# A change to a kernel

A Trainium2 kernel in Tile. Each change is traced through the code before it is run; then its result is given, and at the end why.

## The inputs

From the reference program:

~~~python
D_MODEL = 1024
BATCH = 1
SEQ = 256
DEPTH = 1
HEAD_DIM = 64
N_HEADS_FOX = 8
N_HEADS_MOBA = 8
FOX_WIDTH = N_HEADS_FOX * HEAD_DIM
MOBA_WIDTH = N_HEADS_MOBA * HEAD_DIM
MIX_WIDTH = FOX_WIDTH + MOBA_WIDTH
IN_WIDTH = 3 * FOX_WIDTH + 3 * MOBA_WIDTH + N_HEADS_FOX
Q_BLOCK = 128
MOBA_BLOCK = 256
MOBA_TOPK = 3
MOBA_Q_CHUNK = 64
NUM_BUCKETS = 32
MAX_DISTANCE = 128
N_EXPERTS = 32
TOP_K = 4
D_EXPERT = D_MODEL
SWIGLU_LIMIT = 7.0
SWIGLU_ALPHA = 1.702
EXPERT_ROW_BLOCK = 128
RMS_EPS = 1e-6
D_FF = 2816
F_GROUPS = 4
F_GROUP_CH = 128
F_WIDTH = F_GROUPS * F_GROUP_CH
DA_HEADS = 4
DA_HEAD_DIM = 64
DA_V_DIM = 2 * DA_HEAD_DIM
QK_WIDTH = DA_HEADS * 2 * DA_HEAD_DIM
V_WIDTH = DA_HEADS * DA_V_DIM
GATE_WIDTH = 2 * D_MODEL
IN_WIDTH_2 = F_WIDTH + 2 * QK_WIDTH + V_WIDTH + GATE_WIDTH
REL_BUCKETS = 32
REL_MAX_DIST = 128
NORM_EPS = 1e-6
SUBLN_EPS = 1e-5
_drawn_inputs = setup_inputs
def setup_inputs(seed=0):
    out = dict(first_inputs(seed))
    for name, value in second_inputs(seed + 1).items():
        if name != "x":
            out[name + "_2"] = value
    return out
def setup_inputs(seed=0):
    import zlib
    import numpy as np
    out = dict(_drawn_inputs(seed))
    spreads = {}
    factors = {'g_post_ffn': 3.39,
     'b_router': 2.841,
     'b_gate_up': 8.0,
     'b_down': 8.0,
     'ffn1_norm_2': 6.884,
     'mix_norm_2': 4.402,
     'lambda_q2_2': 37.52,
     'lambda_k2_2': 200.0,
     'subln_g_2': 179.325,
     'ffn2_norm_2': 29.562,
     'final_norm_2': 22.516,
     'rel_bias_2': 7.101,
     'lambda_k1_2': 4.118}
    for name, (base, spread) in spreads.items():
        noise = np.random.default_rng([zlib.crc32(name.encode()), seed]).standard_normal(out[name].shape)
        drawn = base * np.exp(spread * noise) if base else spread * noise
        out[name] = jnp.asarray(drawn.astype(out[name].dtype))
    for name, factor in factors.items():
        out[name] = (out[name] * factor).astype(out[name].dtype)
    return out
~~~

## The kernel

This version passes the check below. Parts that the changes do not touch are left out, as marked.

~~~python
import numpy as np
from contextlib import ExitStack
import concourse.bass as bass
import concourse.tile as tile
from concourse import mybir
import concourse._compat as _compat
def _quiet(msg, *args, **kwargs):
    pass
_compat.warn_once_per_call_stack = _quiet
_compat.log.warn_once_per_call_stack = _quiet
try:
    bass.log.warn_once_per_call_stack = _quiet
# ... lines 13 to 20 left out
OP = mybir.AluOpType
ET = mybir.EngineType
PSUM = bass.MemoryType.PSUM
AX = mybir.AxisListType
T, D, KD = 256, 1024, 8
NE, SL = 32, 64
# ... lines 27 to 39 left out
def _consts():
# ... lines 41 to 43 left out
    iota = np.tile(np.arange(64), 2)[None, :] + np.zeros((128, 1))
# ... lines 45 to 78 left out
def build(tc, A, out, dbg=None):
# ... lines 80 to 83 left out
    keep = ctx.enter_context(tc.tile_pool(name="keep", bufs=1))
# ... lines 85 to 101 left out
    ident, ones, iota, sel3 = c1[:, 0:128], c1[:, 128:256], c1[:, 256:384], c1[:, 384:416]
# ... lines 103 to 107 left out
    def add(key, src, cols=4096, parts=128):
        plan.append((key, src, cols, parts))
    for n, js in (("ada", (0,)), ("win", (0,)), ("ada", (1,)), ("win", (1,)), ("ada", (2, 3)), ("small", ()),
                  ("win", (2, 5)), ("bexp", ()), ("ada", (4,)), ("win", (3,)), ("ada", (5, 6)), ("win", (4,)),
                  ("ada", (7,)), ("wout", (0,)), ("ada", (8, 9)), ("wout", (1,)), ("ada", (10, 11))):
# ... lines 113 to 142 left out
    tiles = {}
# ... lines 144 to 147 left out
    def fill():
        while state["issued"] < len(plan):
            i = state["issued"]
            key, src, cols, parts = plan[i]
# ... lines 152 to 160 left out
            _, r, n = min(free)
# ... lines 162 to 176 left out
    def chunk(key):
        return tiles[index[key]]
    def release(key):
        i = index[key]
        tiles.pop(i)
        state["done"][i] = len(state["done"])
        fill()
    def split(pool, src, shape, tag, bufs, pattern=None):
# ... lines 185 to 247 left out
    pa = fa.enter_context(tc.tile_pool(name="pa", bufs=1, side="right"))
    fs = ExitStack()
    ps = fs.enter_context(tc.tile_pool(name="psa", bufs=2, space=PSUM))
# ... lines 251 to 253 left out
    pf8 = fh.enter_context(tc.tile_pool(name="pf8", bufs=1, side="right"))
# ... lines 255 to 259 left out
    oh = pa.tile([32, 384], F32, name="st", bufs=2)
# ... lines 261 to 321 left out
    def ada_sum(n, dst, b, row=None, tag="sc", bufs=2):
        row = ada_row.pop(0) if row is None else row
        pm = ps.tile([128, 2, 8], F32, name=tag, bufs=bufs)
        for i in range(2):
            nc.tensor.matmul(pm[:, i, 0:n], lhsT=row[:, 128 * i:128 * i + 128], rhs=sel4[:, 0:n], start=True,
                             stop=True, skip_group_check=True)
        nc.vector.tensor_add(dst, pm[:, :, 0:n], b)
    def sumsq_tile(pool, pst, src, k, n=KD, eng="act"):
        sq = pool.tile([128, T], F32, name="sq", bufs=3)
        nc.scalar.activation(sq, src, AF.Square)
        nc.tensor.matmul(pst, lhsT=ones, rhs=sq, start=(k == 0), stop=(k == n - 1), skip_group_check=True)
# ... lines 333 to 350 left out
    first = [ps.tile([128, 2, T], F32, name="vv", bufs=2) for _ in range(2)]
    first += [ps.tile([128, 2, T], F32, name="mm") for _ in range(2)]
    def first_products(n, k):
        wh, wl = ws.get()
        for j in range(4):
            s = slice(128 * j, 128 * j + 128)
# ... lines 357 to 371 left out
    def high(k):
        ht[k] = pa.tile([128, T], F32, name="sq", bufs=3)
        nc.scalar.activation(ht[k], xr[:, k], AF.Identity, bias=mod[:, k:k + 1], scale=gm[:, k:k + 1])
        nc.scalar.activation(hh[:, k], ht[k], AF.Copy)
# ... lines 376 to 399 left out
    def moba_table():
# ... lines 401 to 404 left out
        tb = pa.tile([8, 384], F32, name="st", bufs=2)
# ... lines 406 to 422 left out
    def proj_tile(st, p, bh, bl, kk=KD, ahead=True):
        for h in range(kk // 4):
            wh, wl = st.get()
            for i in range(4):
                k = 4 * h + i
                s = slice(128 * i, 128 * i + 128)
                mm3(p, wh[:, s], wl[:, s], bh[:, k], bl[:, k], k == 0, k == kk - 1)
            if ahead:
                st.ahead()
    def proj_tok(st, p, bh, bl, between=None):
        for k in range(KD):
            if between:
                between(k)
            wh, wl = st.get()
            for tt in range(2):
                s = slice(128 * tt, 128 * tt + 128)
                mm3(p[tt], bh[:, k, s], bl[:, k, s], wh, wl, k == 0, k == KD - 1)
            st.ahead()
        return p
    bg = keep.tile([128, 3072], BF, name="bg")
    def expert_bias(i):
        b = chunk(("bexp",)) if i < 8 else None
        s, r = zip(*((slice(384 * j, 384 * j + 384), rest[:, 384 * (j % 4):384 * (j % 4) + 384])
                     for j in (i, i - 1, i - 3)))
        if i < 8:
            nc.scalar.activation(bg[0:96, s[0]], b[0:96, s[0]], AF.Copy)
            nc.gpsimd.tensor_tensor(r[0][0:64], b[0:64, s[0]], bg[0:64, s[0]], op=OP.subtract)
        if 1 <= i < 9:
            nc.scalar.activation(bg[0:64, s[1]], r[1][0:64], AF.Copy)
# ... lines 452 to 454 left out
        if i == 7:
            release(("bexp",))
    def q_tile(n, j):
        p = ps.tile([128, T], F32, name="mm")
        proj_tile(ws, p, hh, hl)
        nc.scalar.activation(qT[n][:, j], p, AF.Copy, scale=0.125)
# ... lines 461 to 465 left out
    for j in range(2):
        nc.vector.tensor_copy(kT["a"][:, 2 * j:2 * j + 2], first[2 + j])
        nc.scalar.activation(qT["a"][:, 2 * j:2 * j + 2], first[j], AF.Copy, scale=0.125)
# ... lines 469 to 474 left out
    az = pa.tile([32, T], F32, name="sq", bufs=3)
# ... lines 476 to 479 left out
    nc.vector.scalar_tensor_tensor(az, z, -1.0, z, op0=OP.mult, op1=OP.max)
    nc.scalar.activation(az, az, AF.Exp, scale=-1.0)
    nc.vector.tensor_scalar(az, az, 1.0, None, op0=OP.add)
    nc.scalar.activation(az, az, AF.Ln)
    nc.vector.scalar_tensor_tensor(z, z, 0.0, az, op0=OP.min, op1=OP.subtract)
    def cum_of(hd):
        cum[hd] = pf8.tile([32, T], F32R, name="cumS", bufs=2)
        nc.scalar.activation(cum[hd], cum["A"], AF.Copy, scale=sel32[0:32, hd:hd + 1])
    def forget_a():
        p = ps.tile([128, 2, 32], F32, name="sc", bufs=2)
        for tt in range(2):
            nc.tensor.transpose(p[:, tt], z[:, 128 * tt:128 * tt + 128], ident[0:32, 0:32])
        nc.vector.tensor_copy(lfT, p)
    def forget_b():
        pc = ps.tile([32, T], F32, name="sc", bufs=2)
        for tt in range(2):
# ... lines 496 to 499 left out
        cum["A"] = pf8.tile([32, T], F32, name="z")
        nc.scalar.activation(hi, pc, AF.Copy)
        nc.vector.tensor_tensor(lo, pc, hi.bitcast(F32), op=OP.subtract)
        for i, o in ((0, cum["A"]), (3, cumB)):
# ... lines 504 to 514 left out
    for tt, p in enumerate(proj_tok(ws, [ps.tile([128, 512], F32, name="mm") for _ in range(2)], hh, hl, between)):
        nc.vector.tensor_copy(vt["a"][:, tt], p)
    PT = {}
    def head(h):
        return ("a", h) if h < 8 else ("b", h - 8)
    def scores(h):
# ... lines 521 to 529 left out
        for i, nk in enumerate((128, 256)):
            qs = slice(128 * i, 128 * i + 128)
            if fox:
                nc.tensor.matmul(p[:, i], lhsT=cs[:, qs], rhs=cumB, start=True, stop=False, skip_group_check=True)
            nc.tensor.matmul(p[:, i, 0:nk], lhsT=q[r0:r0 + 64, tl, qs], rhs=k[r0:r0 + 64, tl, 0:nk], start=not fox,
                             stop=True, skip_group_check=True)
# ... lines 536 to 551 left out
    def trans(h):
        s, _ = PT[h]
# ... lines 554 to 556 left out
        st_[h] = pa.tile([128, 384], F32, name="st", bufs=2)
        if h % 2 or h > 7:
            nc.scalar.activation(st_[h], pt, AF.Copy)
        else:
            nc.vector.tensor_copy(st_[h], pt)
    def pv(h):
        n, hd = head(h)
        _, sm = PT.pop(h)
        st = st_.pop(h)
# ... lines 566 to 569 left out
        o = slice(64 * (h % 2), 64 * (h % 2) + 64)
        v = vt[n][:, :, 64 * hd:64 * hd + 64]
        nc.tensor.matmul(pm_[:, 0, o], lhsT=st[:, 0:128], rhs=v[:, 0], start=True, stop=True, skip_group_check=True)
        nc.tensor.matmul(pm_[:, 1, o], lhsT=st[:, 128:256], rhs=v[:, 0], start=True, stop=False,
                         skip_group_check=True)
        nc.tensor.matmul(pm_[:, 1, o], lhsT=st[:, 256:384], rhs=v[:, 1], start=False, stop=True,
                         skip_group_check=True)
        for i in range(2):
            nc.vector.tensor_scalar(mx[:, i, o], pm_[:, i, o], sm[:, i:i + 1], None, op0=OP.mult)
    def mixT(j, tag="sc", bufs=2):
        _, mx = pmix.pop(j)
# ... lines 581 to 583 left out
        nc.scalar.activation(mh[:, j], pt, AF.Copy)
        nc.vector.tensor_tensor(ml[:, j], pt, mh[:, j].bitcast(F32), op=OP.subtract)
    proj_out("b")
    for h in range(8):
# ... lines 588 to 602 left out
        if h == 0:
            pvb = [ps.tile([128, 512], F32, name="vv", bufs=2) for _ in range(2)]
        if h < 2:
            for k in range(4 * h, 4 * h + 4):
# ... lines 607 to 609 left out
                for tt in range(2):
                    t_ = slice(128 * tt, 128 * tt + 128)
                    mm3(pvb[tt], hh[:, k, t_], hl[:, k, t_], wh, wl, k == 0, k == 7)
                ws.ahead()
        elif h < 4:
            q_tile("b", 2 * h - 3)
        elif h < 7:
# ... lines 617 to 637 left out
    def out_products(n):
        for _ in range(n):
# ... lines 640 to 643 left out
            s = slice(128 * tt, 128 * tt + 128)
# ... lines 645 to 660 left out
    def along(dst, col, tag="sc", bufs=2, cs=(0, 1)):
        for c in cs:
            p = ps.tile([128, 512], F32, name=tag, bufs=bufs)
            for i in range(4):
                nc.tensor.matmul(p[:, 128 * i:128 * i + 128], lhsT=col[:, 4 * c + i:4 * c + i + 1].to_broadcast(
                    [128, 128]), rhs=ident, start=True, stop=True, skip_group_check=True)
            if dst[0] is None or c and dst[1] is None:
                dst[c] = p
            elif len(dst) == 2:
                nc.scalar.activation(dst[c], p, AF.Copy)
            else:
                for i in range(2):
                    nc.scalar.activation(dst[2 * c + i], p[:, 256 * i:256 * i + 256], AF.Copy)
    def logits_rows(t, tag, bufs):
        p = ps.tile([128, T], F32, name=tag, bufs=bufs)[:, t]
        for i in range(2):
            for g in range(4):
                k = 4 * i + g
                nc.tensor.matmul(p[32 * g:32 * g + 32], lhsT=gain_["w"][:, k], rhs=xT[:, k, t], start=(i == 0),
                                 stop=(i == 1), skip_group_check=True)
        return p
    def logits_sum(dst, row):
        nc.tensor.matmul(dst, lhsT=row, rhs=sel3, start=True, stop=True, skip_group_check=True)
    for h in range(8, 17):
# ... lines 685 to 718 left out
        if h == 15:
            xt = pa.tile([128, 2, D], F32, name="qkb")
            nc.scalar.dma_start(xt, A["x"])
            lgk = keep.tile([128, KD, NE], F32, name="wr")
            xw = lgk[:, 4:6]
            p = logits_rows(slice(0, T), "sc", 2)
# ... lines 725 to 741 left out
    def ada_last(r, i):
        w = chunk(("ada", 10 + r))
        for g in range(4):
            k = 4 * i + g
            nc.tensor.matmul(pa_[32 * g:32 * g + 32], lhsT=cs32[:, k, 5 - r:37 - r], rhs=w[:, 512 * k:512 * k + 512],
                             start=(r + i == 0), stop=(r + i == 2), skip_group_check=True)
        if i:
            release(("ada", 10 + r))
# ... lines 750 to 767 left out
    def half(c):
        return slice(512 * c, 512 * c + 512)
# ... lines 770 to 779 left out
    def taken(tt, eng):
        for c in range(2):
            d, p = xT[:, 4 * c:4 * c + 4, 128 * tt:128 * tt + 128], flip.pop((tt, c))
            if eng[c] == "a":
                nc.scalar.activation(d, p, AF.Copy)
# ... lines 785 to 790 left out
    def gain_h2(tt):
        for i in range(4):
            s = slice(256 * i, 256 * i + 256)
            nc.gpsimd.tensor_mul(h2t[:, tt, s], xt[:, tt, s], gfb[i])
    gfb = [pa.tile([128, 256], F32, name="mix", bufs=4) for _ in range(4)]
    pl = ps.tile([128, 2, NE], F32, name="mix", bufs=1)
    posm = keep.tile([128, 2, NE], F32, name="posm")
    gate = keep.tile([128, 2, NE], F32, name="gate")
# ... lines 799 to 804 left out
    def logits_of(tt):
        t = slice(128 * tt, 128 * tt + 128)
# ... lines 807 to 849 left out
    rows = [pa.tile([128, 256], F32, name="sq", bufs=3) for _ in range(2)]
    for i in range(2):
        nc.scalar.activation(rows[i], pa_[:, 256 * i:256 * i + 256], AF.Copy)
    for tt in range(2):
# ... lines 854 to 858 left out
    for tt in range(2):
# ... lines 860 to 865 left out
    nc.tensor.matmul(pp[:, 0], lhsT=strict, rhs=mk[:, 0], start=True, stop=True, skip_group_check=True)
    nc.tensor.matmul(pp[:, 1], lhsT=ones, rhs=mk[:, 0], start=True, stop=False, skip_group_check=True)
    nc.tensor.matmul(pp[:, 1], lhsT=strict, rhs=mk[:, 1], start=False, stop=True, skip_group_check=True)
    pcnt = ps.tile([1, NE], F32, name="mm", bufs=2)
    for tt in range(2):
        nc.tensor.matmul(pcnt, lhsT=ones[:, 0:1], rhs=mk[:, tt], start=(tt == 0), stop=(tt == 1))
    m_, b_ = (t[:, 40:48].rearrange("p (j i) -> p i j", i=4) for t in (mod, b_ada))
    nc.vector.tensor_scalar(posm, mk, -BIG, BIG, op0=OP.mult, op1=OP.add)
    h2_rows(0)
    nc.vector.tensor_tensor(posm, posm, pp, op=OP.add)
    S0 = lgk[:, 4:8].rearrange("p (a b) e -> p a (b e)", a=2)
    for tt in range(2):
        nc.vector.tensor_scalar(S0[:, tt], iota[:, 0:SL], posm[:, tt, 0:1], None, op0=OP.is_equal)
# ... lines 879 to 886 left out
    for i in range(4):
        nc.tensor.matmul(pm[:, i], lhsT=rows[i // 2][:, 128 * (i % 2):128 * (i % 2) + 128], rhs=sel4[:, 0:2], start=True,
                         stop=True, skip_group_check=True)
    p = ps.tile([128, 4, 128], F32, name="pt", bufs=1)
    for tt in range(2):
        for k in range(KD):
            nc.tensor.matmul(p[:, k % 4, 64 * (k // 4):64 * (k // 4) + 64], lhsT=h2t[:, tt, 128 * k:128 * k + 128],
                             rhs=S0[:, tt], start=(tt + k == 0), stop=(tt == 1), skip_group_check=True)
    nc.vector.tensor_add(m_, pm, b_)
    nc.vector.tensor_mul(gtf, mod[:, 40:48], V("g_post_ffn"))
    dump("posm", posm)
# ... lines 898 to 901 left out
    xe = pe.tile([128, 4, 128], F32, name="xe", bufs=2)
    nc.scalar.activation(xe, p, AF.Copy)
    fs.close()
    ps = fm.enter_context(tc.tile_pool(name="pse", bufs=1, space=PSUM, reuse_waits="tile"))
    big = ExitStack()
    pacc = big.enter_context(tc.tile_pool(name="pacc", bufs=1, space=PSUM, side="right", reuse_waits="tile"))
    acc2 = [pacc.tile([128, 2, T], F32, name=f"acc{i}") for i in range(4)]
    acc = [acc2[k // 2][:, k % 2] for k in range(KD)]
    sel = pe.tile([128, NE], BF, name="sel")
    nc.vector.tensor_copy(sel, sel3)
    def onehot(e, S=None):
        made, S = S, pe.tile([128, 2, SL], F32, name="S", bufs=2) if S is None else S
        for tt in range(2):
            if made is None:
                nc.vector.tensor_scalar(S[:, tt], iota[:, 0:SL], posm[:, tt, e:e + 1], None, op0=OP.is_equal)
        return S
    def shifted(e, n):
# ... lines 919 to 927 stand in the diff
                                    gate[:, tt, e:e + 1], op0=OP.is_equal, op1=OP.mult)
        return S
    def slots(e, r):
        po = shifted(e, 32 + SL * r)
        S = pe.tile([128, 2, SL], F32, name="Sz", bufs=1)
        pair = pe.tile([128, 2, 128], F32, name="Sgz", bufs=1)
        for tt in range(2):
            nc.vector.tensor_scalar(S[:, tt], iota[:, 0:SL], po[:, tt:tt + 1], None, op0=OP.is_equal)
            nc.vector.tensor_scalar(pair[:, tt], iota, po[:, tt:tt + 1], gate[:, tt, e:e + 1], op0=OP.is_equal,
                                    op1=OP.mult)
        return S, pair
    def gather(S):
        p = ps.tile([128, 512], F32, name="rot", bufs=1)
        for tt in range(2):
            for h in range(2):
                nc.tensor.matmul(p[64 * h:64 * h + 64], lhsT=S[:, tt], rhs=h2t[:, tt, 512 * h:512 * h + 512],
                                 start=(tt == 0), stop=(tt == 1), skip_group_check=True)
        x = pe.tile([128, 512], F32, name="xg", bufs=1)
        nc.scalar.activation(x, p, AF.Copy)
# ... lines 947 to 957 stand in the diff
        w = pl8.tile([128, D], F32, name="wz", bufs=1)
        nc.sync.dma_start(w, src)
        return w
    def gate_up(e, x, p, ks):
        lse = sel[0:96, e:e + 1].to_broadcast([96, 32])
        for k in ks:
            w = chunk(("gu", e, max(k, 0) // 2)).rearrange("p (k f) -> p k f", k=2)
            for g in range(4):
                c = slice(512 * g, 512 * g + 512)
                if k < 0:
                    nc.tensor.matmul(p[32 * g:32 * g + 32], lhsT=lse, rhs=bg[0:96, c], start=True, stop=False,
                                     skip_group_check=True)
# ... lines 970 to 977 stand in the diff
        nc.scalar.activation(s, g, AF.Sigmoid, scale=1.702)
        nc.vector.tensor_scalar(l, p[64:128], 7.0, -7.0, op0=OP.min, op1=OP.max)
# ... lines 980 to 994 stand in the diff
                             stop=False, skip_group_check=True)
        for c in range(2):
            w = chunk(("dn", e, c)).rearrange("p (k f) -> p k f", k=4)
            for j in range(4):
                for g in range(4):
# ... lines 1000 to 1013 stand in the diff
        for tt in range(2):
            nc.vector.tensor_scalar(S[:, tt, 0:32], iota[:, 0:32], po[:, tt:tt + 1], None, op0=OP.is_equal)
        p = ps.tile([128, 2, T], F32, name="rot", bufs=1)
        for tt in range(2):
            for g in range(4):
                nc.tensor.matmul(p[32 * g:32 * g + 32, 0], lhsT=S[:, tt, 0:32], rhs=h2t[:, tt, T * g:T * g + T],
                                 start=(tt == 0), stop=(tt == 1), skip_group_check=True)
        x = pe.tile([128, T], F32, name="SgTz", bufs=1)
        nc.scalar.activation(x, p[:, 0], AF.Copy)
# ... lines 1023 to 1053 stand in the diff
            nc.tensor.transpose(p[:, j], a[:, 128 * j:128 * j + 128], ident)
# ... lines 1055 to 1065 stand in the diff
                                     start=True, stop=False, skip_group_check=True)
                else:
# ... lines 1068 to 1077 stand in the diff
                                 rhs=s[64 * o:64 * o + 64, :], start=False, stop=False, skip_group_check=True)
    bias2 = keep2.tile([128, 4, 2, T], F32, name="bias2")
    bscr = {}
    def buckets():
        pk = pl8.tile([128, T], I32, name="pk")
        pq = pl8.tile([128, 2], I32, name="pq")
        nc.gpsimd.dma_start(pk, bass.AP(tensor=A["pos"].tensor, offset=A["pos"].offset, ap=[[0, 128], [1, T]]))
        nc.gpsimd.dma_start(pq, A["pos"].rearrange("(a p) -> p a", p=128))
        bscr["b"] = bucket = pl8.tile([128, 2, T], BF, name="bucket")
        def hl(t, shape, nm):
            parts = []
            for i, (op, by) in enumerate(((OP.arith_shift_right, 12), (OP.bitwise_and, 4095))):
                ti = pl8.tile([128, 512], I32, name="aTz")[:, 0:shape[1]]
                nc.vector.tensor_scalar(ti, t, by, None, op0=op)
                if nm == "pk":
                    tf = pl8.tile([128, 512], F32, name=("yr", "wz")[i], bufs=1)[:, 0:T]
                else:
                    tf = pl8.tile(shape, F32, name=nm + str(i))
                nc.vector.tensor_copy(tf, ti)
                parts.append(tf)
            hi, lo = parts
# ... lines 1099 to 1101 left out
        rel = pl8.tile([128, 2, T], F32, name="rel", bufs=1)
        for a in range(2):
            r1 = pl8.tile([128, 512], F32, name="aTz")[:, 0:T]
# ... lines 1105 to 1107 left out
        n = pl8.tile([128, 2, T], F32, name="nrel")
# ... lines 1109 to 1114 left out
    def bias_step(b):
        m = pl8.tile([128, 2, T], U8, name="bm", bufs=1)
        nc.vector.tensor_scalar(m, bscr["b"], float(b), None, op0=OP.is_equal)
# ... lines 1118 to 1127 left out
    def ffn_pieces(n):
        gu_, dn_ = [], []
        for t in range(NFF):
            gu_.append([((n, "gu", t // 2), lambda c, t=t, i=i, h=h: c.rearrange("p (k n) -> p k n", k=KD)[
                :, 4 * h:4 * h + 4, 256 * i + 128 * (t % 2):256 * i + 128 * (t % 2) + 128],
                t % 2 == 1 and i == 1 and h == 1) for i in range(2) for h in range(2)])
            dn_.append([((n, "dn", t // 4), lambda c, t=t, h=h: c[:, 1024 * (t % 4) + 512 * h:
# ... lines 1135 to 1144 left out
        pieces += cols(("win2", j))
    for j in range(KD):
        pieces += [cols(("wf",), 4, KD)[j], cols(("wa",), 4, KD)[j]]
    pieces += by_half(cols(("wout2", 0))) + cols(("wout2", 1)) + ffn_pieces("ffn2")
    def gates():
        for tt in range(2):
            nc.scalar.activation(gate[:, tt], lg[:, tt], AF.Exp, bias=nm2[:, tt:tt + 1])
            nc.vector.scalar_tensor_tensor(gate[:, tt], gate[:, tt], 1.0, mk[:, tt], op0=OP.mult, op1=OP.mult,
                                           accum_out=gs[:, tt:tt + 1])
        nc.vector.reciprocal(gs, gs)
        for tt in range(2):
            nc.vector.tensor_scalar(gate[:, tt], gate[:, tt], gs[:, tt:tt + 1], None, op0=OP.mult)
        dump("gate", gate)
    gates()
# ... lines 1159 to 1165 stand in the diff
            close_ring()
            pl8 = fm.enter_context(tc.tile_pool(name="pl8", bufs=1, side="right", reuse_waits="tile"))
            buckets()
        if e == NE - 1:
            close_ring()
# ... lines 1171 to 1211 stand in the diff
        for _ in range(2):
            if steps and e >= 2:
                steps.pop(0)()
    full = [ET.PE, ET.Activation, ET.DVE, ET.SP]
    why = "a count of at most 256 tokens"
    v = nc.values_load(cnt[0:1, NE:NE + 1], engines=full, min_val=0, max_val=T, skip_runtime_bounds_check_because=why)
    with tc.If(v > 32 + SL):
        for e in range(NE):
            v = nc.values_load(cnt[0:1, e:e + 1], engines=full, min_val=0, max_val=T,
                               skip_runtime_bounds_check_because=why)
            with ExitStack() as st:
# ... lines 1223 to 1235 stand in the diff
            nc.scalar.activation(sq, acc2[k // 2], AF.Square)
            if 1 < k < KD - 1:
                nc.vector.tensor_add(sq, sq, sums)
            if k < KD - 1:
                sums = sq
    for n, q in enumerate((sums, sq)):
        for i in range(2):
            nc.tensor.matmul(pss, lhsT=ones, rhs=q[:, i], start=(n + i == 0), stop=(n + i == 2),
                             skip_group_check=True)
    ws.ahead(1)
    ws.ahead(2, nc.gpsimd)
    rs_y = keep.tile([128, KD, T], F32, name="bias8")[:, 0]
    v = pe.tile([128, 512], F32, name="xg", bufs=1)[:, 0:T]
    nc.vector.tensor_scalar(v, pss, 1.0 / D, 1e-6, op0=OP.mult, op1=OP.add)
# ... lines 1250 to 1256 left out
    pg = fb.enter_context(tc.tile_pool(name="pg", bufs=1, space=PSUM, reuse_waits="tile"))
    def begin(xh, xl, g, make_x, add, third):
        p = []
        pss = pg.tile([128, T], F32, name="ss", bufs=1)
        w = []
        sums = []
        def products(k):
            if k == 0:
                p[:] = [pg.tile([128, 2, T], F32, name="gu", bufs=3) for _ in range(2)]
            if k % 4 == 0:
                w[:] = [ws.get() for _ in range(4)]
            s = slice(128 * (k % 4), 128 * (k % 4) + 128)
# ... lines 1269 to 1271 left out
        def high(k):
            nc.scalar.activation(xh[:, k], xT[:, k], AF.Copy, scale=V(g, k))
        def low(*ks):
            for k in ks:
# ... lines 1276 to 1283 left out
        def sum_of(sq, start, stop):
            for i in range(2):
                nc.tensor.matmul(pss, lhsT=ones, rhs=sq[:, i], start=start and i == 0, stop=stop and i == 1,
                                 skip_group_check=True)
# ... lines 1288 to 1308 left out
        else:
            for k in range(KD + 2):
# ... lines 1311 to 1319 left out
                elif 3 < k < KD:
                    low(k - 2)
                elif k == KD:
# ... lines 1323 to 1334 left out
    def ffn(n, g, make_x, add):
# ... lines 1336 to 1347 left out
        def gu(t):
            p = pg.tile([128, 2, T], F32, name="gu", bufs=3)
# ... lines 1350 to 1359 left out
        def dn(ts):
            for h in range(2):
                w = [ws.get() for _ in ts]
                if len(ts) > 1 and h == 1:
                    ws.ahead(4)
                for i in range(4):
                    j = 4 * h + i
                    c = slice(128 * i, 128 * i + 128)
# ... lines 1368 to 1374 left out
        for t in range(2, NFF):
            gu(t)
            dn([t - 2])
        dn([NFF - 2, NFF - 1])
        fx.close()
        return pd
    def mixer(make_x):
        fx = ExitStack()
        pmx = fx.enter_context(tc.tile_pool(name="pmx", bufs=1, side="right", reuse_waits="tile"))
# ... lines 1384 to 1391 left out
        nc.gpsimd.dma_start(lam, A["lam"])
        nc.gpsimd.dma_start(dft, A["dft"])
        held = [rings[1]["pool"].tile([128, 4096], F32, name=f"ring{i}") for i in range(2)]
# ... lines 1395 to 1399 left out
        def pt(evac):
            p = pg.tile([128, 2, T], F32, name="gu", bufs=3)[:, 0]
            proj_tile(ws, p, xh, xl)
            evac(p)
        def ptok(dst):
            p = [pg.tile([128, 512], F32, name="gu", bufs=3) for _ in range(2)]
            for tt, p in enumerate(proj_tok(ws, p, xh, xl)):
                nc.scalar.activation(dst[:, tt], p, AF.Copy, scale=rt[:, tt:tt + 1])
        att = {}
        def sc2(h, qt):
            pr = []
            sm = pmx.tile([128, 2], F32, name="sm2", bufs=3)
            nm = pmx.tile([128, 2], F32, name="nm2", bufs=3)
            pps = [ps_.tile([128, T], F32, name="sc", bufs=2) for _ in range(2)]
# ... lines 1414 to 1416 left out
            for m in range(2):
# ... lines 1418 to 1421 left out
                pr.append(s)
            nc.vector.reciprocal(sm, sm)
            nc.vector.tensor_mul(sm[:, 1:2], sm[:, 1:2], nlam)
            nc.vector.tensor_scalar(pr[0], pr[0], sm[:, 0:1], None, op0=OP.mult)
            nc.vector.scalar_tensor_tensor(pr[0], pr[1], sm[:, 1:2], pr[0], op0=OP.mult, op1=OP.add)
            att[h, qt] = pr[0]
        o8 = keep.tile([128, KD, T], F32R, name="bias8")
        oh, ol = o8[:, 0:4], o8[:, 4:8]
        at_, o_ = {}, {}
        def pa(h):
            p = ps_.tile([128, 2, T], F32, name="at", bufs=1)
# ... lines 1433 to 1436 left out
            at_[h] = pmx.tile([128, 2, T], F32, name="atT", bufs=2)
            nc.scalar.activation(at_[h], p, AF.Copy)
        def pb(h):
            at = at_.pop(h)
            po = ps_.tile([128, T], F32, name="ot", bufs=1)
            for kt in range(2):
                nc.tensor.matmul(po, lhsT=v2[:, kt, 128 * h:128 * h + 128], rhs=at[:, kt], start=(kt == 0),
                                 stop=(kt == 1), skip_group_check=True)
# ... lines 1445 to 1449 left out
        def pc(h):
            o, sq = o_.pop(h)
            po = pg.tile([128, T], F32, name="ss", bufs=1)
            nc.tensor.matmul(po, lhsT=ones, rhs=sq, start=True, stop=True, skip_group_check=True)
            ro = rstd_of(pmx, po, 128, 1e-5)
            nc.vector.tensor_mul(o, o, ro)
            nc.scalar.activation(oh[:, h], o, AF.Copy)
# ... lines 1457 to 1459 left out
        def fa(g):
            c = dft
            p = ps_.tile([128, 2, T], F32, name="at", bufs=1)
            for i in range(2):
                for tt in range(2):
                    nc.tensor.matmul(p[:, i], lhsT=u2[:, tt, 128 * g:128 * g + 128],
                                     rhs=c[:, 512 * i + T * tt:512 * i + T * tt + T], start=(tt == 0),
                                     stop=(tt == 1), skip_group_check=True)
            at_[g] = pmx.tile([128, 2, T], F32, name="atT", bufs=2)
            nc.scalar.activation(at_[g], p, AF.Copy)
        def fb(g):
            c, v = dft, at_.pop(g)
            po = ps_.tile([128, T], F32, name="ot", bufs=1)
            for i in range(2):
                nc.tensor.matmul(po, lhsT=c[:, 1024 + 128 * i:1152 + 128 * i], rhs=v[:, i], start=(i == 0),
                                 stop=(i == 1), skip_group_check=True)
            nc.scalar.activation(yh[:, g], po, AF.Copy)
# ... lines 1477 to 1479 left out
        def gate(j):
# ... lines 1481 to 1501 left out
        prt = ps_.tile([128, 2, T], F32, name="at", bufs=1)
        for tt in range(2):
# ... lines 1504 to 1514 left out
        for j in range(16):
            for f, *a in steps[j]:
                f(*a)
            gate(j)
# ... lines 1519 to 1526 left out
        def split_merged(nt):
            m = ms[nt]
            nc.scalar.activation(gh[:, nt], m[:, 0], AF.Copy)
            nc.gpsimd.tensor_tensor(gl[:, nt], m[:, 0], gh[:, nt].bitcast(F32), op=OP.subtract)
        for nt in range(KD):
            p = pg.tile([128, 2, T], F32, name="gu", bufs=3)
# ... lines 1533 to 1553 left out
    def out_proj(k):
        def second_half(t):
            wh, wl = ws.get()
            for i in range(4):
                s = slice(128 * i, 128 * i + 128)
                mm3(po[t], wh[:, s], wl[:, s], gh[:, 4 + i], gl[:, 4 + i], False, i == 3)
            ws.ahead()
        if k == 0:
            pp = [pg.tile([128, 2, T], F32, name="gu", bufs=3) for _ in range(2)]
            for t in range(4):
                po[t] = pp[t // 2][:, t % 2]
                wh, wl = ws.get()
                for i in range(4):
                    s = slice(128 * i, 128 * i + 128)
# ... lines 1568 to 1575 left out
        elif 1 < k < 6:
            po[k + 2] = pg.tile([128, 2, T], F32, name="gu", bufs=3)[:, 0]
            proj_tile(ws, po[k + 2], gh, gl, KD, k < 5)
        elif k == 6:
# ... lines 1580 to 1585 left out
    for k in range(KD):
        half_down(pd, k)
        if k % 2:
            sq = xsq[:, k - 1:k + 1]
            nc.scalar.activation(sq, xT[:, k - 1:k + 1], AF.Square)
            if k < KD - 1:
                nc.scalar.activation(xg[:, k], xT[:, k], AF.Copy, scale=V("final_norm_2", k))
# ... lines 1593 to 1595 left out
    pss = pg.tile([128, T], F32, name="ss", bufs=1)
    for n, sq in enumerate(sums):
        for i in range(2):
            nc.tensor.matmul(pss, lhsT=ones, rhs=sq[:, i], start=(n + i == 0), stop=(n + i == len(sums)),
                             skip_group_check=True)
# ... lines 1601 to 1606 left out
    for c in (slice(0, 1), slice(1, 3), slice(3, 5), slice(5, 8)):
# ... lines 1608 to 1622 left out
def _layout(inp):
# ... lines 1624 to 1654 left out
    a["w_gate_up"] = np.ascontiguousarray(f["w_gate_up"][0])
    a["w_down"] = np.ascontiguousarray(f["w_down"][0])
# ... lines 1657 to 1680 left out
~~~

## The check

Each version is built for the chip and then run in the instruction-level simulator with its race detector on. The run must end, and the outputs must be finite and agree with the reference within bounds. A version can fail by a data race, a semaphore race, a deadlock, NaN or inf, wrong values, a read of memory that it has not written, or a refusal by the build. The simulator fills memory that was never written with NaN and refuses most reads of bytes that still belong to an earlier tile. Tile gives a tile its slot at its first write; tiles of one tag take their slots in the order in which the code first writes them, while other ready work may be reordered; a deadlock over slots is found when the kernel is built.

## Change 1, to the kernel above

~~~diff
--- before.py
+++ after.py
@@ -919,9 +919,15 @@
         po = pe.tile([128, 2], F32, name="poz", bufs=2)
         nc.vector.tensor_scalar(po, posm[:, :, e], float(-n), None, op0=OP.add)
         return po
-    def gated(e, b):
+    def new(name):
+        return pe.tile([128, 4, 128], F32, name=name) if name == "aT" else pe.tile([128, 512], F32, name=name)
+    def gated2(e, S):
+        for tt in range(2):
+            nc.vector.tensor_scalar(S[:, tt], iota, posm[:, tt, e:e + 1], gate[:, tt, e:e + 1], op0=OP.is_equal,
+                                    op1=OP.mult)
+        return S
+    def gated(e, b, S):
         po = shifted(e, 32 * b) if b else posm[:, :, e]
-        S = pe.tile([128, 2, 128], F32, name="Sgz" if b else "Sg", bufs=1 if b else 2)
         for tt in range(2):
             nc.vector.tensor_scalar(S[:, tt].rearrange("p (g s) -> p g s", g=4),
                                     iota[:, None, 0:32].to_broadcast([128, 4, 32]), po[:, tt:tt + 1],
@@ -947,11 +953,10 @@
         return x
     def gatherT(x, r=0):
         return turn4(x, pl8.tile([128, 4, 128], F32, name="xez") if r else pe.tile([128, 4, 128], F32, name="xe", bufs=2))
-    def sgT(Sg, r=0):
+    def sgT(Sg, s):
         p = ps.tile([128, T], F32, name="rot", bufs=1)
         for tt in range(2):
             nc.tensor.transpose(p[:, 128 * tt:128 * tt + 128], Sg[:, tt], ident)
-        s = pe.tile([128, T], F32, name="SgT" + ("z" if r else ""), bufs=1 if r else 2)
         nc.scalar.activation(s, p, AF.Copy)
         return s
     def again(src):
@@ -970,8 +975,8 @@
                 else:
                     nc.tensor.matmul(p[32 * g:32 * g + 32], lhsT=x(k), rhs=w[:, k % 2, c], start=False,
                                      stop=(k == KD - 1), skip_group_check=True)
-    def act(p, z=""):
-        l = pe.tile([64, 512], F32, name="lq" + z)
+    def act(p, l):
+        l = l[0:64]
         g = pe.tile([128, 512], F32, name="glu", bufs=1)[0:64]
         nc.vector.tensor_scalar(g, p[0:64], 7.0, None, op0=OP.min)
         s = pe.tile([128, 512], F32, name="sig", bufs=1)[0:64]
@@ -980,15 +985,15 @@
         nc.vector.scalar_tensor_tensor(l, l, 1.0, g, op0=OP.add, op1=OP.mult)
         nc.vector.tensor_mul(l, l, s)
         return l
-    def actT(l, z=""):
+    def actT(l, at):
         p = ps.tile([128, 4, 64], F32, name="rot", bufs=1)
         for j in range(4):
             nc.tensor.transpose(p[:, j], l[:, 128 * j:128 * j + 128], ident[0:64, 0:64])
-        at = pe.tile([128, 4, 64], F32, name="aT" + z)
+        at = at[:, 0:2].rearrange("p a b -> p (a b)").rearrange("p (j s) -> p j s", j=4)
         nc.scalar.activation(at, p, AF.Copy)
         return at
-    def down(e, at, z=""):
-        p = ps.tile([128, 512], F32, name="h", bufs=3)[:, 0:T]
+    def down(e, at, p, y):
+        p, y = p[:, 0:T], y[:, 0:T]
         lse = sel[0:96, e:e + 1].to_broadcast([96, 32])
         for g in range(4):
             nc.tensor.matmul(p[32 * g:32 * g + 32], lhsT=lse, rhs=bg[0:96, 2048 + T * g:2048 + T * g + T], start=True,
@@ -1000,14 +1005,13 @@
                     nc.tensor.matmul(p[32 * g:32 * g + 32], lhsT=at[:, j, 32 * c:32 * c + 32],
                                      rhs=w[:, j, T * g:T * g + T], start=False, stop=(c == 1 and j == 3),
                                      skip_group_check=True)
-        y = pe.tile([128, T], F32, name="y" + z, bufs=1 if z else 2)
         nc.scalar.activation(y, p, AF.Copy)
         return y
-    def combine(y, s, stop=False, ks=range(KD)):
-        for k in ks:
+    def combine(y, s):
+        for k in range(KD):
             g, i = k // 2, k % 2
             nc.tensor.matmul(acc[k], lhsT=y[32 * g:32 * g + 32, 128 * i:128 * i + 128], rhs=s[32 * g:32 * g + 32, :],
-                             start=False, stop=stop, skip_group_check=True)
+                             start=False, stop=False, skip_group_check=True)
     def gather_z(e):
         po = shifted(e, 64)
         S = pe.tile([128, 2, SL], F32, name="Sz", bufs=1)
@@ -1023,31 +1027,33 @@
         for c in range(2):
             nc.tensor.transpose(p[:, 1, 128 * c:128 * c + 128], x[:, 128 * c:128 * c + 128], ident)
         nc.scalar.activation(xz, p[:, 1], AF.Copy)
-    def round_gate_up(e, xe):
-        pg = ps.tile([128, 512], F32, name="h", bufs=3)
-        pl_ = ps.tile([128, 512], F32, name="h", bufs=3)
+    def gate_up2(e, x, pg, pl_, ks, again_=False):
         lse = sel[0:96, e:e + 1].to_broadcast([96, SL])
-        for k in range(-1, KD):
+        for k in ks:
+            w = None if again_ else chunk(("gu", e, max(k, 0) // 2)).rearrange("p (k f) -> p k f", k=2)
             for i, p in enumerate((pg, pl_)):
-                wk = None if k < 0 else again(A["w_gate_up"][e, 128 * k:128 * k + 128, 1024 * i:1024 * i + 1024])
+                if k >= 0:
+                    wk = again(A["w_gate_up"][e, 128 * k:128 * k + 128, 1024 * i:1024 * i + 1024]) if again_ else \
+                        w[:, k % 2, 1024 * i:1024 * i + 1024]
                 for hf in range(2):
                     if k < 0:
                         c = 1024 * i + 512 * hf
                         nc.tensor.matmul(p[64 * hf:64 * hf + 64], lhsT=lse, rhs=bg[0:96, c:c + 512], start=True,
                                          stop=False, skip_group_check=True)
                     else:
-                        nc.tensor.matmul(p[64 * hf:64 * hf + 64], lhsT=xe[:, k % 4, 64 * (k // 4):64 * (k // 4) + 64],
+                        nc.tensor.matmul(p[64 * hf:64 * hf + 64], lhsT=x[:, k % 4, 64 * (k // 4):64 * (k // 4) + 64],
                                          rhs=wk[:, 512 * hf:512 * hf + 512], start=False, stop=(k == KD - 1),
                                          skip_group_check=True)
+    def act2(pg, pl_, l, at):
         g = pe.tile([128, 512], F32, name="glu", bufs=1)
         nc.vector.tensor_scalar(g, pg, 7.0, None, op0=OP.min)
         s = pe.tile([128, 512], F32, name="sig", bufs=1)
         nc.scalar.activation(s, g, AF.Sigmoid, scale=1.702)
-        nc.vector.tensor_mul(s, g, s)
-        l = pl8.tile([128, 512], F32, name="yr")
         nc.vector.tensor_scalar(l, pl_, 7.0, -7.0, op0=OP.min, op1=OP.max)
-        nc.vector.scalar_tensor_tensor(l, l, 1.0, s, op0=OP.add, op1=OP.mult)
-        return turn4(l, pl8.tile([128, 512], F32, name="aTz")[:, :].rearrange("p (a b) -> p a b", a=4))
+        nc.vector.scalar_tensor_tensor(l, l, 1.0, g, op0=OP.add, op1=OP.mult)
+        for c in (slice(0, 256), slice(256, 512)):
+            nc.vector.tensor_mul(l[:, c], l[:, c], s[:, c])
+        return turn4(l, at)
     def turn4(a, t):
         p = ps.tile([128, 4, 128], F32, name="rot", bufs=1)
         for j in range(4):
@@ -1055,11 +1061,13 @@
         for j in (0, 2):
             nc.scalar.activation(t[:, j:j + 2], p[:, j:j + 2], AF.Copy)
         return t
-    def round_down(e, at):
-        py = ps.tile([128, 512], F32, name="h", bufs=3)
+    def down2(e, at, py, y, again_=False):
         lse = sel[0:96, e:e + 1].to_broadcast([96, SL])
         for k in range(-1, KD):
-            wk = None if k < 0 else again(A["w_down"][e, 128 * k:128 * k + 128, :])
+            if again_ and k >= 0:
+                wk = again(A["w_down"][e, 128 * k:128 * k + 128, :])
+            elif k >= 0:
+                wk = chunk(("dn", e, k // 4)).rearrange("p (k f) -> p k f", k=4)[:, k % 4]
             for o in range(2):
                 if k < 0:
                     nc.tensor.matmul(py[64 * o:64 * o + 64], lhsT=lse, rhs=bg[0:96, 2048 + 512 * o:2560 + 512 * o],
@@ -1068,10 +1076,10 @@
                     nc.tensor.matmul(py[64 * o:64 * o + 64], lhsT=at[:, k % 4, 64 * (k // 4):64 * (k // 4) + 64],
                                      rhs=wk[:, 512 * o:512 * o + 512], start=False, stop=(k == KD - 1),
                                      skip_group_check=True)
-        y = pl8.tile([128, 512], F32, name="yr")
-        nc.scalar.activation(y, py, AF.Copy)
+        nc.scalar.activation(y[:, 0:256], py[:, 0:256], AF.Copy)
+        nc.vector.tensor_copy(y[:, 256:512], py[:, 256:512])
         return y
-    def round_combine(y, s):
+    def combine2(y, s):
         for dd in range(4):
             for o in range(2):
                 nc.tensor.matmul(acc[4 * o + dd], lhsT=y[64 * o:64 * o + 64, 128 * dd:128 * dd + 128],
@@ -1159,7 +1167,6 @@
     for i in range(4):
         nc.vector.memset(acc2[i], 0.0)
     onehot(0, S0)
-    pend = None
     fw = ExitStack()
     for e in range(NE):
         if e == 2:
@@ -1171,41 +1178,51 @@
             close_ring()
             pws = fw.enter_context(tc.tile_pool(name="pws", bufs=1, reuse_waits="tile"))
             ws = Stream(pws, pieces, 8)
-        Sg = gated(e, 0)
         S = onehot(e + 1) if e + 1 < NE else None
         v = nc.values_load(cnt[0:1, e:e + 1], engines=[ET.PE, ET.Activation, ET.DVE], min_val=0, max_val=T,
                            skip_runtime_bounds_check_because="a count of at most 256 tokens")
         xz = pe.tile([128, T], F32, name="xz")
         p0, p1, p2 = (ps.tile([128, 512], F32, name="h", bufs=3) for _ in range(3))
-        for j in range(4):
-            ks = range(-1 if j == 0 else 2 * j, 2 * j + 2)
-            gate_up(e, lambda k: xe[:, k % 4, 64 * (k // 4):64 * (k // 4) + 32], p0, ks)
-            with tc.If(v > 32):
-                gate_up(e, lambda k: xe[:, k % 4, 64 * (k // 4) + 32:64 * (k // 4) + 64], p1, ks)
+        parts = ((0,), (1,), (2,), (3,)) if e < 3 else ((0, 1), (2, 3))
+        for js in parts:
+            ks = range(-1 if js[0] == 0 else 2 * js[0], 2 * js[-1] + 2)
+            with tc.If(v > 32) as big_:
+                gate_up2(e, xe, p0, p1, ks)
                 with tc.If(v > SL):
-                    if j == 0:
+                    if js[0] == 0:
                         gather_z(e)
                     gate_up(e, lambda k: xz[:, 128 * (k % 2) + 32 * (k // 2):128 * (k % 2) + 32 * (k // 2) + 32], p2, ks)
-            release(("gu", e, j))
-            if j == 0 and S is not None:
+            with big_.Else():
+                gate_up(e, lambda k: xe[:, k % 4, 64 * (k // 4):64 * (k // 4) + 32], p0, ks)
+            for j in js:
+                release(("gu", e, j))
+            if js[-1] == 1 and S is not None:
                 x = gather(S)
-            if j == 1 and S is not None:
-                xn = gatherT(x)
-            if j == 2:
-                st = sgT(Sg)
-        l = act(p0)
-        if pend is not None:
-            combine(*pend)
-        y = down(e, actT(l))
-        pend = (y, st)
-        with tc.If(v > 32):
-            lz = act(p1, "z")
-            sz = sgT(gated(e, 1), 1)
-            combine(down(e, actT(lz, "z"), "z"), sz)
+        if S is not None:
+            xn = gatherT(x)
+        st = pe.tile([128, T], F32, name="SgT")
+        at, l, y = new("aT"), new("lin"), new("y")
+        Sg = pe.tile([128, 2, 128], F32, name="Sg")
+        with tc.If(v > 32) as big_:
+            sgT(gated2(e, Sg), st)
+            act2(p0, p1, l, at)
+        with big_.Else():
+            sgT(gated(e, 0, Sg), st)
+            actT(act(p0, l), at)
+        d = ps.tile([128, 512], F32, name="h", bufs=3)
+        with tc.If(v > 32) as big_:
+            down2(e, at, d, y)
+            combine2(y, st)
             with tc.If(v > SL):
-                lz = act(p2, "z")
-                sz = sgT(gated(e, 2), 1)
-                combine(down(e, actT(lz, "z"), "z"), sz)
+                az = new("aT")
+                actT(act(p2, new("lin")), az)
+                yz = new("y")
+                down(e, az, ps.tile([128, 512], F32, name="h", bufs=3), yz)
+                combine(yz, sgT(gated(e, 2, pe.tile([128, 2, 128], F32, name="Sgz")),
+                                pe.tile([128, T], F32, name="SgTz")))
+        with big_.Else():
+            down(e, at, d, y)
+            combine(y, st)
         for j in range(2):
             release(("dn", e, j))
         xe = xn
@@ -1223,13 +1240,16 @@
                 for r in range(1, 4):
                     st.enter_context(tc.If(v > 32 + SL * r))
                     S, Sz = slots(e, r)
-                    az = round_gate_up(e, gatherT(gather(S), r))
-                    round_combine(round_down(e, az), sgT(Sz, r))
+                    xr_ = gatherT(gather(S), r)
+                    pr = [ps.tile([128, 512], F32, name="h", bufs=3) for _ in range(2)]
+                    gate_up2(e, xr_, *pr, range(-1, KD), True)
+                    at_ = act2(*pr, new("lin"), new("aT"))
+                    combine2(down2(e, at_, ps.tile([128, 512], F32, name="h", bufs=3), new("y"), True),
+                             sgT(Sz, pe.tile([128, T], F32, name="SgTz")))
     nc.scalar.preload_act_table_set(LNEXP)
     pss = ps.tile([128, T], F32, name="rot", bufs=1)
     sums = []
     for k in range(KD):
-        combine(*pend, True, (k,))
         if k % 2:
             sq = pe.tile([128, 512], F32, name=("sig", "xe", "xe", "glu")[k // 2], bufs=1 + (1 < k < 6))[
                 :, :].rearrange("p (i t) -> p i t", i=2)
~~~

### Trace

1. Hunks in order.
 - `new(name)` makes `aT` [128,4,128] or a [128,512] tile in pool `pe`. `gated2` and `gated` now fill a caller's tile.
 - `sgT`, `act`, `actT`, `down` take destination tiles. `actT` writes a view over `at[:, 0:2]`.
 - `combine` loses `stop` and `ks`.
 - `round_gate_up`, `round_down`, `round_combine` become `gate_up2`/`act2`, `down2`, `combine2`, fed by ring chunks or by `again`.
 - `pend` goes away.
 - The expert loop now has three `If`/`Else` pairs sharing `st`, `at`, `l`, `y`, `Sg`, `d`.
 - The tail rounds use the new helpers. The last `combine(*pend, True, (k,))` is gone.

2. PSUM banks. `acc0` to `acc3` are [128,2,256] fp32, 2 KiB each, so 4 banks; `h` has bufs=3 and `rot` bufs=1, so 8 banks in all. Per expert `h` serves `p0, p1, p2, d` and, past 64 tokens, a fifth tile. `p0` and `p1` have their last readers in the second `If`/`Else`, before `d` is first written. So `d` takes one of their slots and the fifth tile the other, while `p2` keeps its slot until `act(p2, ...)`. Three slots suffice.

3. Wide path, count above 32. `gate_up2` writes `p[64*hf:64*hf+64]`: 64 slots per feature half, 512 fp32 columns, one bank. k=-1 is the bias with `start=True`, and k=7 has `stop=True`. For `k=5`, `xe[:, 1, 64:128]` matches the layout `gather` and `turn4` produce. `w[:, k % 2, 1024*i:1024*i+1024]` fits the 2048 columns of a gate/up row. The two bias groups share a bank but sit at partitions 0-63 and 64-127, different quadrants, so by the Trainium skill's PSUM page one `first_mm` does not clear the other's written bits.

4. `act2` leaves `l` whole, and `turn4` fills all four `t[:, j]`. `down2` reads `at[:, k % 4, 64*(k//4):...]`, the same layout. `gated2` compares the position with `iota`, which is 0..63 twice, so `sgT` yields rows 64*o+s. `combine2` pairs `y[64*o:64*o+64]` with `s[64*o:64*o+64]`. Values agree on this path.

5. Removal of `pend`: each expert now adds into `acc` itself before the next begins, so the last expert is not lost. Dropping `stop=True` costs nothing on the chip, since the PSUM page says `last_mm` behaves like flags 0.

6. Lifetimes under the new sharing, tag `y`. `y = new("y")` is made outside the branches. In the `If`: `down2(e, at, d, y)` then `combine2(y, st)`. Then, nested in the same `If`: `yz = new("y")`, first written by `down(e, az, ..., yz)`. After that, in the `Else`: `down(e, at, d, y)` and `combine(y, st)`. Is the outer `y` released before `yz` is written? A tile's release depends on all its accessors, and two of the outer `y`'s accessors are traced in the `Else`, behind `yz`.

7. Tag `aT` has the same shape. `az = new("aT")` is first written by `actT(...)` in the nested `If`, while the outer `at` still has a reader in the `Else`, `down(e, at, d, y)`. The `Else` never executes with the nested branch, but the tile handles are common to both, and one build covers both.

8. How many slots do those tags have? `new` passes no `bufs`, so the pool default applies, and the line creating `pe` is left out. Printed evidence points to one: tags wanting two say so (`"S", bufs=2`, `"xe", bufs=2`, `"poz", bufs=2`), every printed SBUF pool has `bufs=1`, and the new `Sgz` and `SgTz` calls without `bufs` share tags with calls saying `bufs=1`. With one slot, the nested `If` needs a slot that is freed only after the `Else`, and an `If` is scheduled as one unit, so the `Else` cannot supply the release earlier. That is a wait cycle over slots for e=0, which the build finds. With two slots it would not arise.

9. Tag `lin`: the outer `l` is used only in the earlier `If`/`Else`, so `act(p2, new("lin"))` finds a released slot. `SgTz`: the tile `x` in `gather_z` has its last reader in that function, so the later one is free. `Sgz` and `Sg` are separate tags. None of these add a cycle.

10. Narrow path, at most 32 tokens. `actT` rebinds its local `at` to `at[:, 0:2]` viewed as (j=4, s=64) and returns that view. The caller discards it: `actT(act(p0, l), at)`, then `down(e, at, d, y)` with the raw [128,4,128] tile. `down` reads `at[:, j, 32*c:32*c+32]`. Flat offsets written are 64*j, that is 0, 64, 128, 192; offsets read are 128*j, that is 0, 128, 256, 384. For j=1 it gets j=2's data. For j=2 and 3 it reads bytes 1024 to 2047 of the tile, which this branch never wrote.

11. Does a line in `down` repair that? Its only rebinding is `p, y = p[:, 0:T], y[:, 0:T]`, so no. The path must run: 256 tokens times 4 over 32 experts averages 32, so at least one expert has 32 or fewer. The nested `actT(..., az); down(e, az, ...)` has the same mismatch.

12. Tail rounds. `again_=True` skips `chunk` and uses `again`, and `new("lin")`, `new("aT")`, `new("y")` are each made once per round with readers that precede the next round. No cycle there.

13. Weighing. Two faults stand. The stale half of `at` is certain at run time and would appear as a read of unwritten or earlier bytes. The slot cycle on `y` and `aT` comes sooner, at the build, and does not depend on counts; it does depend on the unprinted default of `pe`, which printed usage strongly suggests is one. The forecast is a deadlock over slots at the build, with the stale read next if the build goes through.

Verdict before the run: it deadlocks (chance of passing: 3 in 100).

### Result

The version deadlocked.

~~~text
DeadlockException: Deadlock detected!
Tile aT_2466 (needed by I-2465, BassTileConditionalBlock from kernel.py::1216) is waiting for a slot of tag 'aT' (without tag= or offset=, a tile's tag is its name) of pool 'pe' (bufs=1); all of that tag's slots are held by aT_2390.
If the tiles on a line above must be live at the same time, raise bufs= for their tag or give some of them another tag.
  line 1696, in kernel: with tile.TileContext(nc) as tc:
~~~

## Trying a fix

Steps 7 and 8 found it: aT_2466 is `az`, aT_2390 the outer `at` holding the one slot of tag `aT` in `pe`. Step 6's `yz` has the same slip. Reusing `at` and `y` needs no slot. Step 10's view mismatch is mended in `actT`, which serves both callers.

~~~diff
--- before.py
+++ after.py
@@ -990,5 +990,5 @@
         for j in range(4):
             nc.tensor.transpose(p[:, j], l[:, 128 * j:128 * j + 128], ident[0:64, 0:64])
-        at = at[:, 0:2].rearrange("p a b -> p (a b)").rearrange("p (j s) -> p j s", j=4)
+        at = at[:, :, 0:64]
         nc.scalar.activation(at, p, AF.Copy)
         return at
@@ -1215,9 +1215,7 @@
             combine2(y, st)
             with tc.If(v > SL):
-                az = new("aT")
-                actT(act(p2, new("lin")), az)
-                yz = new("y")
-                down(e, az, ps.tile([128, 512], F32, name="h", bufs=3), yz)
-                combine(yz, sgT(gated(e, 2, pe.tile([128, 2, 128], F32, name="Sgz")),
+                actT(act(p2, new("lin")), at)
+                down(e, at, ps.tile([128, 512], F32, name="h", bufs=3), y)
+                combine(y, sgT(gated(e, 2, pe.tile([128, 2, 128], F32, name="Sgz")),
                                 pe.tile([128, T], F32, name="SgTz")))
         with big_.Else():
~~~

`down2` and `combine2` finish with `at` and `y` before the nested branch rewrites them, so tracked dependencies replace two slot requests and no SBUF is added. `actT` now writes columns 0 to 63 of each of four rows, exactly where `down` reads. `h` still needs three slots. The remaining risks are the ring, whose size is not printed, now that one `If` uses two gate/up chunks, and `acc` never receiving `stop=True`. Passing is likelier than not. Chance of passing: 77 in 100.

The patched version passed the check.

The run confirms that the patched version builds, ends and agrees with the reference; it was not run on a chip. The patch cures the slot fault and keeps the shared tiles. With the tiles shared, `actT`'s copy into `at` waits for `down2`'s reads of `at`, and `down`'s copy into `y` waits for `combine2`'s reads. Both hunks ran together, so the `at[:, :, 0:64]` hunk is not proven alone.

## Why change 1 failed

A tile's slot is freed only after all its accessors, in both branches of an `If`/`Else` that is scheduled as one unit. The outer `at` and `y` are used in the `Else`, so a tile of the same one-slot tag first written in the `If` after them waits on the `Else` behind it. Before the change the tiles past 32 tokens had tags of their own, `"aT" + z` and `"y" + z`, and no `Else` read the outer ones.

On a chip. The build stops while the instructions are being ordered, so no program exists and nothing reaches a chip.

The trace in hindsight. The forecast was right. Steps 6 to 8 decided it. Step 8 inferred one slot because the line creating `pe` is left out, and the message settles it with `bufs=1`.

Step 1 is false in saying that three `If`/`Else` pairs share `st`, `at`, `l`, `y`, `Sg` and `d`: the pair in the `parts` loop touches none of them, and only `st` and `at` are used by both of the other two. Nothing later rests on it.

Step 10 is false in "reads bytes 1024 to 2047": for j=2 and j=3, `at[:, j, 32 * c:32 * c + 32]` over c=0, 1 covers 64 elements each, bytes 1024 to 1279 and 1536 to 1791. Its finding stands on the code: written offsets are 64*j, read offsets 128*j, and the returned view is discarded. No run showed that second fault, since the build stopped first. The patched version does not have it, because `at[:, :, 0:64]` writes where `down` reads.

To carry over. When a tile holds the slot of a one-slot tag, check that it has no use left after the first write of the next tile of that tag, because the slot is freed only after the last use. A use in an `Else` counts, even if the next tile is written only in the `If`. When a helper writes a rearranged view into a caller's tile, check that the next reader, whether it indexes the view or the raw tile, reads the offsets that the view wrote.
